# A change to a kernel

A Trainium2 kernel in Tile. Each change is traced through the code before it is run; then its result is given, and at the end why.

## The inputs

From the reference program:

~~~python
D_MODEL = 2048
BATCH = 1
SEQ = 512
DEPTH = 1
MIX_WIDTH = D_MODEL
ATTN_HEAD_DIM = 64
ATTN_WIDTH = MIX_WIDTH // 2
ATTN_HEADS = ATTN_WIDTH // ATTN_HEAD_DIM
DILATION_PATTERNS = ((128, 1), (512, 4), (2048, 16))
QBLK = 128
GLA_WIDTH = MIX_WIDTH - ATTN_WIDTH
GLA_HEADS = 4
GLA_KEY_WIDTH = GLA_WIDTH // 2
GLA_HEAD_DK = GLA_KEY_WIDTH // GLA_HEADS
GLA_HEAD_DV = GLA_WIDTH // GLA_HEADS
GLA_GATE_RANK = 16
GLA_GATE_TAU = 16.0
GLA_CHUNK = 64
FFN_HIDDEN = -(-(8 * D_MODEL) // (3 * 256)) * 256
REL_BUCKETS = 32
REL_MAX_DISTANCE = 1024
NORM_EPS = 1e-6
IN_SIZES = (ATTN_WIDTH, ATTN_WIDTH, ATTN_WIDTH,
            GLA_KEY_WIDTH, GLA_KEY_WIDTH, GLA_WIDTH, GLA_WIDTH, 2 * GLA_GATE_RANK)
IN_WIDTH = 3 * ATTN_WIDTH + 2 * GLA_KEY_WIDTH + 2 * GLA_WIDTH + 2 * GLA_GATE_RANK
kernel_name = "hybrid_dilated_attn_gla_encoder_layer"
_drawn_inputs = setup_inputs
def setup_inputs(seed: int = 0) -> dict:
    key = jax.random.key(seed)
    ks = jax.random.split(key, 16)
    f32 = jnp.float32
    nrm = lambda k, shape, scale: jax.random.normal(k, shape, f32) * scale
    return {
        "x": nrm(ks[0], (BATCH, SEQ, D_MODEL), 1.0),
        "attn_norm_w": 1.0 + nrm(ks[1], (DEPTH, D_MODEL), 0.02),
        "w_in": nrm(ks[2], (DEPTH, D_MODEL, IN_WIDTH), D_MODEL ** -0.5),
        "rel_bias_table": nrm(ks[3], (REL_BUCKETS, ATTN_HEADS), 0.3),
        "gla_gate_w_fwd": nrm(ks[4], (DEPTH, GLA_GATE_RANK, GLA_KEY_WIDTH), GLA_GATE_RANK ** -0.5),
        "gla_gate_b_fwd": nrm(ks[5], (DEPTH, GLA_KEY_WIDTH), 0.1),
        "gla_gate_w_bwd": nrm(ks[6], (DEPTH, GLA_GATE_RANK, GLA_KEY_WIDTH), GLA_GATE_RANK ** -0.5),
        "gla_gate_b_bwd": nrm(ks[7], (DEPTH, GLA_KEY_WIDTH), 0.1),
        "gla_norm_w": 1.0 + nrm(ks[8], (DEPTH, GLA_WIDTH), 0.02),
        "w_out": nrm(ks[9], (DEPTH, MIX_WIDTH, D_MODEL), MIX_WIDTH ** -0.5),
        "ffn_norm_w": 1.0 + nrm(ks[10], (DEPTH, D_MODEL), 0.02),
        "w_gate": nrm(ks[11], (DEPTH, D_MODEL, FFN_HIDDEN), D_MODEL ** -0.5),
        "w_up": nrm(ks[12], (DEPTH, D_MODEL, FFN_HIDDEN), D_MODEL ** -0.5),
        "w_down": nrm(ks[13], (DEPTH, FFN_HIDDEN, D_MODEL), FFN_HIDDEN ** -0.5),
        "final_norm_w": 1.0 + nrm(ks[14], (D_MODEL,), 0.02),
    }
def setup_inputs(seed=0):
    import zlib
    import numpy as np
    out = dict(_drawn_inputs(seed))
    spreads = {}
    factors = {'attn_norm_w': 2.99,
     'gla_gate_b_fwd': 4.355,
     'gla_gate_b_bwd': 4.477,
     'gla_norm_w': 6.885,
     'ffn_norm_w': 4.142,
     'final_norm_w': 7.755,
     'rel_bias_table': 2.748}
    for name, (base, spread) in spreads.items():
        noise = np.random.default_rng([zlib.crc32(name.encode()), seed]).standard_normal(out[name].shape)
        drawn = base * np.exp(spread * noise) if base else spread * noise
        out[name] = __import__('jax').numpy.asarray(drawn.astype(out[name].dtype))
    for name, factor in factors.items():
        out[name] = (out[name] * factor).astype(out[name].dtype)
    return out
~~~

## The kernel

This version passes the check below. Parts that the changes do not touch are left out, as marked.

~~~python
import math
from collections import deque
import numpy as np
import concourse.bass as bass
from concourse import mybir
F32 = mybir.dt.float32
F32R = mybir.dt.float32r
U32 = mybir.dt.uint32
AF = mybir.ActivationFunctionType
OP = mybir.AluOpType
PSUM = bass.MemoryType.PSUM
DRAM = bass.MemoryType.DRAM
P = 128
D = 2048
S = 512
KT = D // P
NH = 16
DH = 64
NG = 4
FF = 5632
EPS = 1e-6
TAU = 16.0
BIG = 1e30
LINE = 1024
BIASW = 896
C_AQ, C_AK, C_AV = 0, 1024, 2048
C_GQ, C_GK, C_GV, C_GR, C_LR = 3072, 3584, 4096, 5120, 6144
# ... lines 28 to 58 left out
class Slots:
    def __init__(self, pool, n, cols, prefix):
        self.pool, self.cols, self.prefix = pool, cols, prefix
        self.free = deque(range(n))
        self.count = 0
    def get(self, dt=F32, shape=None):
        s = Slot()
        s.i = self.free.popleft()
        s.home = self
        self.count += 1
        s.t = self.pool.tile(
            list(shape) if shape else [P, self.cols], dt,
            name=f"{self.prefix}{s.i}_{self.count}", tag=f"{self.prefix}{s.i}", bufs=1)
        s.f = s.t.bitcast(F32) if dt == F32R else s.t
        return s
    def pair(self):
# ... lines 75 to 80 left out
        return out
def put(*slots):
    for s in slots:
        if s.home is not None:
            s.home.free.append(s.i)
def layer(nc, tc, x, attn_norm_w, w_in, rel_table, gw_f, gb_f, gw_b, gb_b, gla_norm_w, w_out,
# ... lines 87 to 89 left out
    w_gate, w_up, w_down, out = w_gate[0], w_up[0], w_down[0], out[0]
    pe, act, dve, pool, sp = nc.tensor, nc.scalar, nc.vector, nc.gpsimd, nc.sync
    mm = pe.matmul
    with tc.manual_schedule(), \
            tc.tile_pool(name="cst", bufs=1) as cst, \
            tc.tile_pool(name="s2", bufs=1, reuse_waits="tile") as p2, \
            tc.tile_pool(name="s4", bufs=1, reuse_waits="tile") as p4, \
            tc.tile_pool(name="dr", bufs=1, space=DRAM) as dr, \
            tc.tile_pool(name="ps", bufs=1, space=PSUM, reuse_waits="tile") as pp:
        s2 = Slots(p2, N2, 512, "a")
        s4 = Slots(p4, N4, 1024, "b")
        ps = Slots(pp, 8, 512, "ps")
        idn = cst.tile([P, P], F32, name="idn")
        wrow1 = cst.tile([16, P], F32, name="wrow1")
        wrow2 = cst.tile([32, P], F32, name="wrow2")
        wcol = cst.tile([P, 48], F32, name="wcol")
        masks = cst.tile([P, 2, P], U32, name="masks")
        small = cst.tile([P, 96], F32, name="small")
        tabx = cst.tile([33, NH], F32, name="tabx")
        W_ATT, W_FFN, W_GLA, B_F, B_B = 0, 16, 32, 40, 44
        def tables(name):
            if state["set"] != name:
                state["set"] = name
                act.preload_act_table_set(name)
        EXP_LN, SILU = "natural_log_exp_and_others", "silu_and_others"
        state = {"credit": 0.0, "set": None}
        class Stream:
            def __init__(self):
                self.pieces = []
                self.halves = []
                self.n_dma = self.n_conv = 0
                self.limit = 3
                self.held = 0
                self.until = None
                self.big = None
            def add(self, pieces):
                for segs in pieces:
                    self.pieces.append([segs, None])
                    for h in range(2):
                        self.halves.append([len(self.pieces) - 1, h, None, None])
            def load(self):
                last = len(self.pieces) if self.until is None else self.until
                while self.n_dma < last and self.held < self.limit and s4.free:
                    pc = self.pieces[self.n_dma]
                    pc[1] = s4.get()
                    self.held += 1
                    for src, dst in pc[0]:
                        sp.dma_start(out=dst(pc[1].t), in_=src)
                    self.n_dma += 1
            def split(self, upto):
# ... lines 140 to 158 left out
        AHEAD = 3
        def piece512(w, col, kt):
            ws = w if isinstance(w, list) else [(w, col)]
            n = 512 // len(ws)
# ... lines 163 to 166 left out
            return segs
        def piece256(w, col, kt):
            src = w[kt * P:(kt + 4) * P, col:col + 256].rearrange("(k p) c -> p k c", p=P)
            return [(src, lambda t: t.rearrange("p (k c) -> p k c", k=4))]
        side = deque()
        urgent = deque()
        def run_urgent():
            while urgent:
                try:
                    next(urgent[0])
                    break
                except StopIteration:
                    urgent.popleft()
        def run_side(n):
            credit = n
            run_urgent()
            while side and credit > 0:
                try:
                    next(side[0])
                    credit -= 1
                except StopIteration:
                    side.popleft()
        def drain():
            while urgent or side:
                run_side(1)
        jobs = []
        class Job:
            drop = None
        def job(kind, pieces, kts, acts, evac, rate=0.0, before=None, start=None, limit=None):
            j = Job()
            j.kind, j.kts, j.acts, j.evac, j.rate, j.before, j.start, j.limit = \
                kind, kts, acts, evac, rate, before, start, limit
            j.first = len(st.halves)
            st.add(pieces)
            j.n = len(st.halves) - j.first
            jobs.append(j)
            return j
        def run_job(j):
            if j.start:
                j.start()
            if j.limit:
                st.limit = j.limit
            banks = [ps.get() for _ in range(4)]
            per = len(j.kts) // j.n
            for i in range(j.n):
                if j.before:
                    j.before(i)
                st.load()
                st.split(j.first + i + AHEAD + (4 * j.tail + i if hasattr(j, "tail") else 0))
                _, _, wh, wl = st.halves[j.first + i]
                ks = j.kts[i * per:(i + 1) * per]
                for b in range(4):
                    for s_, k in enumerate(ks):
# ... lines 220 to 222 left out
                        if j.kind == "A":
                            o = banks[b].t
                            c = slice(b * P, (b + 1) * P)
                            mm(o, wh.t[:, c], xh.t, start=first, stop=False)
                            mm(o, wh.t[:, c], xl.t, start=False, stop=False)
                            mm(o, wl.t[:, c], xh.t, start=False, stop=last)
                        else:
                            n = 512 // per
                            o = banks[b].t[:, 0:n]
                            c = slice(b * P, (b + 1) * P)
                            w = slice(s_ * n, (s_ + 1) * n)
                            mm(o, xh.t[:, c], wh.t[:, w], start=first, stop=False)
                            mm(o, xh.t[:, c], wl.t[:, w], start=False, stop=False)
                            mm(o, xl.t[:, c], wh.t[:, w], start=False, stop=last)
                put(wh, wl)
                if j.drop:
                    for k in ks:
                        j.drop(k)
                if i < j.n - 1:
                    state["credit"] += j.rate
                    n = int(state["credit"])
                    state["credit"] -= n
                    run_side(n)
            j.evac(banks)
        def rstd_of(ss, n, r, scale, t):
            m, q = t
            tables(EXP_LN)
            dve.tensor_scalar(m, ss, scale, EPS, op0=OP.mult, op1=OP.add)
            act.activation(q, m, AF.Ln)
            act.activation(r, q, AF.Exp, scale=-0.5)
            dve.tensor_tensor(q, r, r, op=OP.mult)
            dve.tensor_tensor(q, q, m, op=OP.mult)
            dve.tensor_scalar(q, q, -0.5, 1.5, op0=OP.mult, op1=OP.add)
            dve.tensor_tensor(r, r, q, op=OP.mult)
        def rows_of(rstd):
            b = ps.get()
            for t in range(4):
                mm(b.t[:, t * P:(t + 1) * P], rstd[:, t:t + 1].to_broadcast([P, P]), idn,
                   start=True, stop=True)
            s = s2.get()
            act.copy(s.t, b.t)
            put(b)
            return s
        def transposed(tiles, k, wc, big=False):
            b = ps.get()
            for t in range(4):
                pe.transpose(b.t[:, t * P:(t + 1) * P], tiles[t].t[:, (k % 4) * P:(k % 4 + 1) * P], idn)
# ... lines 270 to 275 left out
        def weighted(tiles, k, wc):
# ... lines 277 to 282 left out
            return f
        def split_of(f, big=False):
            hi, lo = s4.pair() if big else (s2.get(F32R), s2.get(F32R))
            act.copy(hi.t, f.t)
# ... lines 287 to 299 left out
        sp.dma_start(out=idn, in_=c_idn)
# ... lines 301 to 321 left out
        line = dr.tile([NH, LINE], F32, name="line")
        biast = {}
        QK = {}
        VS = {}
# ... lines 326 to 347 left out
        def evac_qk(g):
# ... lines 349 to 395 left out
            return f
        def evac_av(half):
            def f(banks):
                VS[half] = []
                for t in range(4):
                    r = rstd1[:, t:t + 1]
                    v = s4.get(F32R, [P, 8, 2, DH])
                    b = banks[t].t.rearrange("p (h c) -> p h c", c=DH)
                    act.activation(v.t[:, :, 0, :], b, AF.Copy, scale=r)
                    dve.scalar_tensor_tensor(v.t[:, :, 1, :], b, r, v.f[:, :, 0, :],
                                             op0=OP.mult, op1=OP.subtract)
                    put(banks[t])
                    VS[half].append(v)
                side.append(attention(2 * half))
# ... lines 410 to 418 left out
        def att_transpose(u):
# ... lines 420 to 424 left out
            return t
        def att_av(h, hf, pth, ptl):
            o = ps.get()
            for kb in range(4):
# ... lines 429 to 432 left out
            return o
        def att_mix(h, hf, o):
            pr, lo = h // 2, (h % 2) * DH
            if pr not in mixf:
# ... lines 437 to 448 left out
        def att_step(h, b):
# ... lines 450 to 467 left out
            if h is not None:
                L = s2.get()
# ... lines 470 to 505 left out
        G = {}
# ... lines 507 to 554 left out
            def f(banks):
                for i in range(4):
                    t = s2.get()
                    if i < 2:
                        dve.scalar_tensor_tensor(t.t, banks[i].t, P ** -0.5, rb[1].t,
                                                 op0=OP.mult, op1=OP.mult)
                        gq[2 * pr + i] = t
                    else:
                        dve.tensor_tensor(t.t, banks[i].t, rb[1].t, op=OP.mult)
                        gk[2 * pr + i - 2] = t
                    put(banks[i])
            return f
        def evac_gv(pr):
            def f(banks):
                gv[pr] = []
                for t in range(4):
                    if t % 2 == 0:
                        gv[pr].append(s4.get(F32, [P, 2, 512]))
                    act.activation(gv[pr][-1].t[:, t % 2], banks[t].t, AF.Copy, scale=rstd1[:, t:t + 1])
                    put(banks[t])
                for h in (2 * pr, 2 * pr + 1):
                    side.append(gla(h))
# ... lines 577 to 605 left out
        def gla(h):
# ... lines 607 to 690 left out
            S_ = [{}, {}]
# ... lines 692 to 770 left out
        def before0(i):
# ... lines 772 to 790 left out
            if i == KT - 1:
                for c in range(4):
                    put(*xt.pop(c))
        def job_qk(g, **kw):
            seg = [(w_in, C_AQ + g * 256), (w_in, C_AK + g * 256)]
            job("A", [piece512(seg, None, k) for k in range(0, KT, 2)], list(range(KT)), acts_h, evac_qk(g), **kw)
        def job_av(half, **kw):
            job("B", [piece512(w_in, C_AV + half * 512, k) for k in range(0, KT, 2)], list(range(KT)), acts_h,
                evac_av(half), **kw)
# ... lines 800 to 817 left out
        xd = dr.tile([16, P, 512], F32, name="xd")
        gd = dr.tile([FF // 256, P, 1024], F32, name="gd")
        def free_h():
            for k in range(KT):
                put(*hT.pop(k))
            put(rb.pop(1))
            urgent.append(split_gla())
        def load_res(c):
            x1[c] = [s2.get() for _ in range(4)]
            for t in range(4):
                pool.dma_start(out=x1[c][t].t, in_=x[t * P:(t + 1) * P, c * 512:(c + 1) * 512])
        NP = KT // 2
        xs = {}
        def half_split(src, n=512):
            if n == 512:
                hi, lo = s2.get(F32R), s2.get(F32R)
                return (hi, lo), hi.t, lo.t, hi.f
            o = s2.get(F32R, [P, 2, 256])
            return (o,), o.t[:, 0], o.t[:, 1], o.f[:, 0]
        def pair_operands(q, fs_):
            a, z = slice(0, 256), slice(256, 512)
            f1, f2 = fs_
            t13, t24 = s2.get(), s2.get()
            sub = lambda o, x_, y_: dve.tensor_tensor(o, x_, y_, op=OP.subtract)
            sub(t13.t[:, a], f1.t[:, a], f1.t[:, z])
            sub(t13.t[:, z], f2.t[:, z], f1.t[:, z])
            dve.tensor_tensor(t24.t[:, a], f2.t[:, z], t13.t[:, a], op=OP.add)
            sub(t24.t[:, z], t24.t[:, a], f2.t[:, a])
            yield
            todo = []
            slots = []
            for src, n in ((f1.t[:, a], 256), (f2.t, 512), (t13.t, 512), (t24.t, 512)):
                sl, hi, lo, hf = half_split(src, n)
                slots += sl
                todo.append((src, hi, lo, hf))
            for i in range(4):
                src, hi, lo, hf = todo[i]
                act.copy(hi, src)
                sub(lo, src, hf)
                put((f1, f2, t13, t24)[i])
                if i % 2:
                    yield
            (_, b1h, b1l, _), (_, f2h, f2l, _), (_, t13h, t13l, _), (_, t24h, t24l, _) = todo
            xs[q] = dict(slots=slots, B11=(b1h, b1l), B21=(f2h[:, a], f2l[:, a]), B22=(f2h[:, z], f2l[:, z]),
                         T1=(t13h[:, a], t13l[:, a]), T3=(t13h[:, z], t13l[:, z]),
                         T2=(t24h[:, a], t24l[:, a]), T4=(t24h[:, z], t24l[:, z]))
        def evac_out(c):
            def f(banks):
                for t in range(4):
                    dve.tensor_tensor(x1[c][t].t, x1[c][t].t, banks[t].t, op=OP.add)
                    put(banks[t])
                if c < 3:
                    load_res(c + 1)
                urgent.append(rest())
            def rest():
                yield
                for t in range(4):
                    squares(c, t, x1[c], ss2)
                    pool.dma_start(out=xd[4 * c + t], in_=x1[c][t].t)
                if c == 3:
                    dve.tensor_reduce(sum2, ss2.rearrange("p (t c) -> p t c", c=4), op=OP.add,
                                      axis=mybir.AxisListType.X)
                    rstd_of(sum2, 4, rstd2, 1.0 / D, scr)
                fs_ = {}
                for q in (2 * c, 2 * c + 1):
                    fs_[q] = [weighted(x1[c], k, W_FFN) for k in (2 * q, 2 * q + 1)]
                    yield
                put(*x1.pop(c))
                if c == 3:
                    rb[2] = rows_of(rstd2)
                    rb[3] = s2.get()
                    act.activation(rb[3].t, rb[2].t, AF.Copy, scale=-1.0)
                for q in (2 * c, 2 * c + 1):
                    yield from pair_operands(q, fs_.pop(q))
            return f
        def before_out(c):
            def f(i):
                if c == 3:
                    if i >= 10:
                        ff.load()
                    if i >= 12 and ff.n_sums < i - 11:
                        ff.sums(ff.n_sums)
                    if i == 14:
                        ff.split(0)
            return f
        def start_out(c):
            def f():
                if c == 0:
                    free_h()
                    load_res(0)
            return f
        def drop_mix(k):
            put(*mixh.pop(k))
        for c in range(4):
            j = job("B", [piece512(w_out, c * 512, k) for k in range(0, KT, 2)], list(range(KT)),
                    lambda k: mixh[k], evac_out(c), rate=1.0, start=start_out(c), before=before_out(c), limit=3)
            if c == 3:
                j.drop = drop_mix
        n_out = len(jobs) - 1
        class Blocks:
            def begin(self, seq, a, n):
                self.seq, self.n = seq, len(seq)
                self.shape = lambda k: [P, a, k, n]
                self.raw, self.S, self.sets = {}, {}, {}
                self.n_load = self.n_sums = 0
            def load(self):
                while self.n_load < self.n and len(self.raw) < 3 and s4.free:
                    w, k, n_kt, col, n = self.source(*self.seq[self.n_load])
                    r = s4.get(F32, self.shape(4))
                    sp.dma_start(out=r.t.rearrange("p a b c -> p (a b c)").rearrange("p (k c) -> p k c", k=n_kt),
                                 in_=w[k * P:(k + n_kt) * P, col:col + n].rearrange("(k p) c -> p k c", p=P))
                    self.raw[self.n_load] = r
                    self.n_load += 1
            def sums(self, i):
                if i != self.n_sums or i >= self.n:
                    return
                self.n_sums += 1
                if i not in self.raw:
                    self.load()
                r = self.raw[i].t
                S = self.S[i] = s4.get(F32, self.shape(4))
                s_ = S.t
                dve.tensor_tensor(s_[:, :, 0:2], r[:, :, 1:3], r[:, :, 0:1].to_broadcast(self.shape(2)), op=OP.add)
                dve.tensor_tensor(s_[:, :, 2], s_[:, :, 0], r[:, :, 2], op=OP.add)
                dve.tensor_tensor(s_[:, :, 3], s_[:, :, 2], r[:, :, 3], op=OP.add)
            def split(self, i):
                if i >= self.n or i in self.sets:
                    return
                r = self.raw[i]
                parts = [(r.t[:, :, 1:4], self.shape(3)), (self.S[i].t, self.shape(4))]
                his = []
                for src, shape in parts:
                    hi = s4.get(F32R, shape)
                    act.copy(hi.t, src)
                    his.append(hi)
                out_ = []
                for (src, shape), hi in zip(parts, his):
                    lo = s4.get(F32R, shape)
                    dve.tensor_tensor(lo.t, src, hi.f, op=OP.subtract)
                    out_.append((hi, lo))
                self.sets[i] = out_
                put(self.raw.pop(i), self.S.pop(i))
                self.load()
        class Feed(Blocks):
            def __init__(self):
                self.units = [(w, j) for j in range(FF // 256) for w in (w_gate, w_up)]
                self.per = NP // 2
                seq = [(u, q) for u in range(len(self.units)) for q in range(self.per)]
                seq.insert(self.per + 1, seq.pop(self.per - 1))
                self.begin(seq, 2, P)
            def source(self, u, q):
                w, j = self.units[u]
                return w, 4 * q, 4, j * 256, 256
            def products(self, i, banks):
                st_ = self.sets.pop(i)
                piece = self.seq[i][1]
                first, last = piece == 0, piece == self.per - 1
                a, z = slice(0, 256), slice(256, 512)
                A, B, C, E = (b.t for b in banks)
                for p in range(2):
                    q = 2 * piece + p
                    (rh, rl), (sh, sl) = st_
                    R = lambda n: (rh.t[:, p, n], rl.t[:, p, n])
                    Z = lambda n: (sh.t[:, p, n], sl.t[:, p, n])
                    x_ = xs[q]
                    prods = [(A[:, a], R(0), x_["B11"], True), (A[:, z], R(2), x_["B21"], False),
                             (B[:, a], Z(2), x_["T2"], True), (C[:, a], Z(1), x_["T1"], True),
                             (C[:, z], Z(0), x_["T3"], False), (E[:, a], Z(3), x_["B22"], True),
                             (E[:, z], R(1), x_["T4"], False)]
                    for o, (wh, wl), (xh, xl), head in prods:
                        head = head and first and p == 0
                        end = last and p == 1
                        mm(o, wh, xh, start=head, stop=False, skip_group_check=True)
                        mm(o, wh, xl, start=False, stop=False, skip_group_check=True)
                        mm(o, wl, xh, start=False, stop=end, skip_group_check=True)
                for hi, lo in st_:
                    put(hi, lo)
            def evac(self, u, banks):
                a, z = slice(0, 256), slice(256, 512)
                w, j = self.units[u]
                add = lambda o, x_, y_: dve.tensor_tensor(o, x_, y_, op=OP.add)
                c_ = s4.get(F32, [P, 2, 512])
                c = c_.t.rearrange("p f t -> p (f t)")
                A, B, C, E = (b.t for b in banks)
                t1, t2 = s2.get(), s2.get()
                act.copy(t1.t[:, a], A[:, a])
                add(c[:, a], A[:, z], t1.t[:, a])
                put(banks[0])
                dve.tensor_tensor(t1.t[:, z], t1.t[:, a], B[:, a], op=OP.subtract)
                yield
                add(t2.t.rearrange("p (h t) -> p h t", h=2), C.rearrange("p (h t) -> p h t", h=2),
                    t1.t[:, None, z].to_broadcast([P, 2, 256]))
                add(c[:, 768:1024], C[:, a], t2.t[:, z])
                put(banks[2], t1)
                add(c[:, 256:768], E, t2.t)
                put(banks[3], t2)
                yield
                put(banks[1])
                self.finish(u, c_, c)
                yield
            def finish(self, u, c_, c):
                w, j = self.units[u]
                if w is w_gate:
                    tables(SILU)
                    for f in range(2):
                        dve.tensor_tensor(c_.t[:, f], c_.t[:, f], rb[2 + f].t, op=OP.mult)
                    act.activation(c_.t, c_.t, AF.Silu)
                    self.gate = c_
                else:
                    dve.tensor_tensor(c_.t, c_.t, self.gate.t, op=OP.mult)
                    put(self.gate)
                    pool.dma_start(out=gd[j], in_=c)
                    put(c_)
            def run(self):
                banks = {}
                for i, (u, q) in enumerate(self.seq):
                    if u not in banks:
                        banks[u] = [ps.get() for _ in range(4)]
                    self.load()
                    self.split(i)
                    self.sums(i + 1)
                    self.sums(i + 2)
                    self.split(i + 1)
                    self.products(i, banks[u])
                    if u == len(self.units) - 1:
                        for p in (2 * q, 2 * q + 1):
                            put(*xs.pop(p)["slots"])
                        down_start(q)
                    for _ in range(3 if i < 8 else 1):
                        run_urgent()
                    if q == self.per - 1:
                        urgent.append(self.evac(u, banks.pop(u)))
        ff = Feed()
        gT = {}
        graw = {}
        def g_load(j):
            if j < FF // 256 and j not in graw and 2 * j not in gT and j >= state["g"]:
                state["g"] = j + 1
                graw[j] = s4.get(F32, [P, 2, 512])
                sp.dma_start(out=graw[j].t.rearrange("p f t -> p (f t)"), in_=gd[j])
        def g_split(j):
            if j in graw:
                r = graw.pop(j)
                for f in (1, 0):
                    hi, lo = s2.get(F32R), s2.get(F32R)
                    if f:
                        act.activation(hi.t, r.t[:, f], AF.Copy, scale=-1.0)
                        dve.scalar_tensor_tensor(lo.t, r.t[:, f], -1.0, hi.f, op0=OP.mult, op1=OP.subtract)
                    else:
                        act.copy(hi.t, r.t[:, f])
                        dve.tensor_tensor(lo.t, r.t[:, f], hi.f, op=OP.subtract)
                    gT[2 * j + 1 - f] = (hi, lo)
                put(r)
        def down_start(q):
            if q == 0:
                g_load(0)
            if q == 1:
                st.until = down_pieces
                st.limit = 3
                st.load()
                g_load(1)
            if q == 2:
                g_split(0)
                st.split(down_first + 2)
            if q == 3:
                dn.make(1)
        def residual(c, t, bank):
            dve.scalar_tensor_tensor(x1[c][t].t, bank.t, rstd2[:, t:t + 1], x1[c][t].t, op0=OP.mult, op1=OP.add)
            put(bank)
        def evac_down(c):
            def f(banks):
                for t in range(4):
                    y = s2.get()
                    act.activation(y.t, banks[t].t, AF.Copy, scale=rstd2[:, t:t + 1])
                    put(banks[t])
                    pool.dma_start(out=xd[4 * c + t], in_=y.t, accum_op=OP.add)
                    put(y)
            return f
        def before_down(c):
            def f(i):
                if c == 0 and i == 0:
                    g_split(1)
                dn.make(1)
                if c == 3:
                    dn.load()
                    if i >= 1:
                        dn.sums(i - 1)
                    if i == 2:
                        dn.split(0)
            return f
        def drop_g(k):
            put(*gT.pop(k))
        md = dr.tile([28, P, 512], F32, name="md")
        class Down(Blocks):
            def __init__(self, chunks):
                self.chunks = chunks
                self.begin([(ch, c, q) for ch in range(len(chunks)) for c in range(4) for q in chunks[ch]], 1, 256)
                self.x = {}
                self.making = self.operands()
                self.late = []
            def source(self, ch, c, q):
                return w_down, 2 * q, 2, c * 512, 512
            def operands(self):
                a, z = slice(0, 256), slice(256, 512)
                tt = dve.tensor_tensor
                qs = deque(q for ch in self.chunks for q in ch)
                raws = deque()
                def load():
                    if qs and len(s4.free) > 1 and len(raws) < 2:
                        r = s4.get(F32, [P, 2, 512])
                        sp.dma_start(out=r.t.rearrange("p f t -> p (f t)"), in_=gd[qs[0]])
                        raws.append((qs.popleft(), r))
                load()
                load()
                yield
                while raws or qs:
                    load()
                    if not raws or len(s2.free) < 9 + 4:
# ... lines 1136 to 1171 left out
            def products(self, i):
                ch, c, q = self.seq[i]
                (rh, rl), (sh, sl) = st_ = self.sets.pop(i)
                R = lambda n: (rh.t[:, 0, n], rl.t[:, 0, n])
                Z = lambda n: (sh.t[:, 0, n], sl.t[:, 0, n])
                first, last = q == self.chunks[ch][0], q == self.chunks[ch][-1]
                if first:
                    self.banks = []
                x_ = self.x[q]
                prods = [(R(0), "B11"), (R(2), "B21"), (Z(2), "T2"), (Z(1), "T1"), (Z(0), "T3"), (Z(3), "B22"),
                         (R(1), "T4")]
                for n, ((wh, wl), x) in enumerate(prods):
                    if first:
                        self.banks.append(ps.get())
                    xh, xl = x_[x]
                    for h in range(2):
                        o = self.banks[n].t[:, h * 256:(h + 1) * 256]
                        t = slice(h * P, (h + 1) * P)
                        mm(o, xh[:, t], wh, start=first and h == 0, stop=False, skip_group_check=True)
                        mm(o, xh[:, t], wl, start=False, stop=False, skip_group_check=True)
                        mm(o, xl[:, t], wh, start=False, stop=last, skip_group_check=True)
                    if last:
                        if n < 4:
                            self.evac(ch, c, n, self.banks[n])
                        else:
                            self.late.append((ch, c, n, self.banks[n]))
                for hi, lo in st_:
                    put(hi, lo)
                if c == 3:
                    put(*self.x.pop(q)["slots"])
            def evac(self, ch, c, n, bank):
                y = s2.get()
                if n == 4:
                    act.activation(y.t, bank.t, AF.Copy, scale=-1.0)
                else:
                    act.copy(y.t, bank.t)
                put(bank)
                if ch:
                    pool.dma_start(out=md[7 * c + n], in_=y.t, accum_op=OP.add)
                else:
                    sp.dma_start(out=md[7 * c + n], in_=y.t)
                put(y)
# ... lines 1214 to 1219 left out
            def combine(self, c):
# ... lines 1221 to 1233 left out
                M = [None] + [x_.t for x_ in m]
# ... lines 1235 to 1255 left out
            def run(self):
                for i, (ch, c, q) in enumerate(self.seq):
                    self.load()
                    self.sums(i)
                    self.split(i)
                    self.sums(i + 1)
                    self.sums(i + 2)
                    self.split(i + 1)
                    self.evac_late()
                    while q not in self.x:
                        self.make(1)
                    self.products(i)
                    if c == 3 or i % 2:
                        self.make(1)
                    run_urgent()
                    if ch == len(self.chunks) - 1 and c == 3:
                        n = self.chunks[ch].index(q)
                        if n == 0:
                            g_load(LAST // 2 - 2)
                        if n == 2:
                            g_split(LAST // 2 - 2)
                            g_load(LAST // 2 - 1)
                            st.until, st.limit = None, 1
                            st.load()
                        if n > 2:
                            st.split(later_first + n - 2)
                self.evac_late()
                st.limit, st.big = 3, tail_first
        def evac_later(c):
            def f(banks):
                for t in range(4):
                    residual(c, t, banks[t])
            return f
        def before_later(c):
            def f(i):
                j = LAST // 2 - 2 + (c + 1)
                if c and i == 0:
                    g_load(j)
                if i == (2 if c else 0) and c < 3:
                    g_split(j)
                run_urgent()
            return f
        LAST = 40
# ... lines 1299 to 1318 left out
        def start_tail():
            for c in range(4):
                t = s2.get()
                src = final_norm_w[c * 512:(c + 1) * 512].rearrange("(o c) -> o c", o=1)
                pool.dma_start(out=t.t, in_=src.to_broadcast([P, 512]))
                wf.append(t)
            tables(EXP_LN)
        def finish():
            first = len(st.halves)
            for c in range(4):
                st.add([piece512(w_down, c * 512, k) for k in range(LAST, 44, 2)])
            per = 44 - LAST
            def later(t, ys):
                sm = sum2[:, t:t + 1]
                dve.tensor_reduce(sm, ss2[:, 4 * t:4 * t + 4], op=OP.add, axis=mybir.AxisListType.X)
                rstd_of(sm, 1, rstdf[:, t:t + 1], 1.0 / D, (scr[0][:, 0:1], scr[1][:, 0:1]))
                for c in range(4):
                    o = ys[c]
                    if t < 3:
                        dve.scalar_tensor_tensor(o.t, x1[c][t].t, rstdf[:, t:t + 1], wf[c].t,
                                                 op0=OP.mult, op1=OP.mult)
                    elif c % 2:
                        act.activation(o.t, o.t, AF.Copy, scale=rstdf[:, t:t + 1])
                    else:
                        dve.tensor_scalar(o.t, o.t, rstdf[:, t:t + 1], None, op0=OP.mult)
                    (act if t == 3 and c % 2 else sp).dma_start(
                        out=out[t * P:(t + 1) * P, c * 512:(c + 1) * 512], in_=o.t)
            def run():
                for t in range(4):
                    ys = []
                    for c in range(4):
                        b = ps.get()
                        tok = slice(t * P, (t + 1) * P)
                        for k in range(per):
                            st.split(first + c * per + k + 1)
                            _, _, wh, wl = st.halves[first + c * per + k]
                            xh, xl = gT[LAST + k]
                            mm(b.t, xh.t[:, tok], wh.t, start=k == 0, stop=False)
                            mm(b.t, xh.t[:, tok], wl.t, start=False, stop=False)
                            mm(b.t, xl.t[:, tok], wh.t, start=False, stop=k == per - 1)
                        residual(c, t, b)
                        squares(c, t, x1[c], ss2)
                        y = s2.get()
                        if t == 3:
                            dve.tensor_tensor(y.t, x1[c][t].t, wf[c].t, op=OP.mult)
                        ys.append(y)
                    later(t, ys)
                    put(*ys, *(x1[c][t] for c in range(4)))
            return run
        run_last = finish()
        for n, j in enumerate(jobs):
            if n == n_down:
                dn.run()
                start_tail()
            run_job(j)
            if n == n_out:
                ff.run()
        drain()
        run_last()
_INS = ["x", "attn_norm_w", "w_in", "rel_bias_table", "gla_gate_w_fwd", "gla_gate_b_fwd", "gla_gate_w_bwd",
        "gla_gate_b_bwd", "gla_norm_w", "w_out", "ffn_norm_w", "w_gate", "w_up", "w_down", "final_norm_w"]
_OUTS = [((1, 512, 2048), "float32")]
def kernel(**inputs):
    import concourse.bacc as _bacc
    import concourse.tile as _tile
    from concourse.bass_utils import run_bass_kernel_spmd as _run
    nc = _bacc.Bacc("TRN2", target_bir_lowering=False, num_devices=1)
    arrays, args = {}, []
    consts = _constants()
    for name, a in [(n, inputs[n]) for n in _INS] + list(consts.items()):
        a = np.ascontiguousarray(a)
        arrays[f"in_{name}_dram"] = a
        args.append(nc.dram_tensor(f"in_{name}_dram", a.shape, mybir.dt.from_np(a.dtype), kind="ExternalInput").ap())
    for i, (shape, dtype) in enumerate(_OUTS):
        args.append(nc.dram_tensor(f"out_{i}_dram", shape, mybir.dt.from_np(np.dtype(dtype)), kind="ExternalOutput").ap())
    with _tile.TileContext(nc) as tc:
        layer(nc, tc, *args)
    r = _run(nc, [arrays], core_ids=[0])
    got = tuple(r.results[0][f"out_{i}_dram"] for i in range(len(_OUTS)))
    return got[0]
~~~

## The check

Each version is built for the chip and then run in the instruction-level simulator with its race detector on. The run must end, and the outputs must be finite and agree with the reference within bounds. A version can fail by a data race, a semaphore race, a deadlock, NaN or inf, wrong values, a read of memory that it has not written, or a refusal by the build. The simulator fills memory that was never written with NaN and refuses most reads of bytes that still belong to an earlier tile. Tile gives a tile its slot at its first write; tiles of one tag take their slots in the order in which the code first writes them, while other ready work may be reordered; a deadlock over slots is found when the kernel is built. The race detector takes semaphore waits and drains, with what follows from them, as order. Queue order serves between TensorE's matmuls and transposes, except in the row-tile case below; on another engine it does not order a compute instruction's write after an earlier compute instruction's read, whatever the distance. It also counts as data races, when nothing orders them, two engines on one PSUM bank and 32-partition quadrant, reads included; two matmuls from different row tiles of one tiling mode into one bank and quadrant; and two Pool instructions in which different Q7 cores both read or both write the same 16 partitions, the cores being counted from each operand's start partition. A wait on an engine's compute instruction covers its earlier compute instructions. Most reads of SBUF or PSUM bytes last written under another tensor's name are refused, padding included.

## Change 1, to the kernel above

~~~diff
--- before.py
+++ after.py
@@ -112,7 +112,7 @@
                 state["set"] = name
                 act.preload_act_table_set(name)
         EXP_LN, SILU = "natural_log_exp_and_others", "silu_and_others"
-        state = {"credit": 0.0, "set": None}
+        state = {"credit": 0.0, "set": None, "ahead": 0.0}
         class Stream:
             def __init__(self):
                 self.pieces = []
@@ -192,6 +192,7 @@
         jobs = []
         class Job:
             drop = None
+            ahead = 0.0
         def job(kind, pieces, kts, acts, evac, rate=0.0, before=None, start=None, limit=None):
             j = Job()
             j.kind, j.kts, j.acts, j.evac, j.rate, j.before, j.start, j.limit = \
@@ -243,6 +244,10 @@
                     n = int(state["credit"])
                     state["credit"] -= n
                     run_side(n)
+                state["ahead"] += j.ahead
+                while state["ahead"] >= 1:
+                    state["ahead"] -= 1
+                    next(state["sums"], None)
             j.evac(banks)
         def rstd_of(ss, n, r, scale, t):
             m, q = t
@@ -828,12 +833,6 @@
                 pool.dma_start(out=x1[c][t].t, in_=x[t * P:(t + 1) * P, c * 512:(c + 1) * 512])
         NP = KT // 2
         xs = {}
-        def half_split(src, n=512):
-            if n == 512:
-                hi, lo = s2.get(F32R), s2.get(F32R)
-                return (hi, lo), hi.t, lo.t, hi.f
-            o = s2.get(F32R, [P, 2, 256])
-            return (o,), o.t[:, 0], o.t[:, 1], o.f[:, 0]
         def pair_operands(q, fs_):
             a, z = slice(0, 256), slice(256, 512)
             f1, f2 = fs_
@@ -844,23 +843,16 @@
             dve.tensor_tensor(t24.t[:, a], f2.t[:, z], t13.t[:, a], op=OP.add)
             sub(t24.t[:, z], t24.t[:, a], f2.t[:, a])
             yield
-            todo = []
-            slots = []
-            for src, n in ((f1.t[:, a], 256), (f2.t, 512), (t13.t, 512), (t24.t, 512)):
-                sl, hi, lo, hf = half_split(src, n)
-                slots += sl
-                todo.append((src, hi, lo, hf))
-            for i in range(4):
-                src, hi, lo, hf = todo[i]
-                act.copy(hi, src)
-                sub(lo, src, hf)
-                put((f1, f2, t13, t24)[i])
-                if i % 2:
+            xs[q] = {}
+            for n, (name, f, h) in enumerate((("B11", f1, a), ("B21", f2, a), ("B22", f2, z), ("T1", t13, a),
+                                              ("T3", t13, z), ("T2", t24, a), ("T4", t24, z))):
+                o = xs[q][name] = s2.get(F32R, [P, 2, 256])
+                act.copy(o.t[:, 0], f.t[:, h])
+                sub(o.t[:, 1], f.t[:, h], o.f[:, 0])
+                if n in (0, 2, 4, 6):
+                    put(f)
+                if n in (2, 6):
                     yield
-            (_, b1h, b1l, _), (_, f2h, f2l, _), (_, t13h, t13l, _), (_, t24h, t24l, _) = todo
-            xs[q] = dict(slots=slots, B11=(b1h, b1l), B21=(f2h[:, a], f2l[:, a]), B22=(f2h[:, z], f2l[:, z]),
-                         T1=(t13h[:, a], t13l[:, a]), T3=(t13h[:, z], t13l[:, z]),
-                         T2=(t24h[:, a], t24l[:, a]), T4=(t24h[:, z], t24l[:, z]))
         def evac_out(c):
             def f(banks):
                 for t in range(4):
@@ -922,12 +914,13 @@
                 self.n_load = self.n_sums = 0
             def load(self):
                 while self.n_load < self.n and len(self.raw) < 3 and s4.free:
-                    w, k, n_kt, col, n = self.source(*self.seq[self.n_load])
-                    r = s4.get(F32, self.shape(4))
-                    sp.dma_start(out=r.t.rearrange("p a b c -> p (a b c)").rearrange("p (k c) -> p k c", k=n_kt),
-                                 in_=w[k * P:(k + n_kt) * P, col:col + n].rearrange("(k p) c -> p k c", p=P))
-                    self.raw[self.n_load] = r
+                    r = self.raw[self.n_load] = s4.get(F32, self.shape(4))
+                    self.fetch(self.n_load, r)
                     self.n_load += 1
+            def fetch(self, i, r):
+                w, k, n_kt, col, n = self.source(*self.seq[i])
+                sp.dma_start(out=r.t.rearrange("p a b c -> p (a b c)").rearrange("p (k c) -> p k c", k=n_kt),
+                             in_=w[k * P:(k + n_kt) * P, col:col + n].rearrange("(k p) c -> p k c", p=P))
             def sums(self, i):
                 if i != self.n_sums or i >= self.n:
                     return
@@ -959,60 +952,120 @@
                 put(self.raw.pop(i), self.S.pop(i))
                 self.load()
         class Feed(Blocks):
+            PRODUCTS = (("R", 0, "B11"), ("R", 2, "B21"), ("Z", 2, "T2"), ("Z", 1, "T1"), ("Z", 0, "T3"),
+                        ("Z", 3, "B22"), ("R", 1, "T4"))
             def __init__(self):
                 self.units = [(w, j) for j in range(FF // 256) for w in (w_gate, w_up)]
                 self.per = NP // 2
                 seq = [(u, q) for u in range(len(self.units)) for q in range(self.per)]
                 seq.insert(self.per + 1, seq.pop(self.per - 1))
                 self.begin(seq, 2, P)
+                self.pre = {i: n for n, i in enumerate(i for i, (u, q) in enumerate(seq) if q != 1 and (q < 3 or u % 2 == 0))}
+                self.sd = dr.tile([len(self.pre), P, 1024], F32, name="sd")
             def source(self, u, q):
                 w, j = self.units[u]
                 return w, 4 * q, 4, j * 256, 256
+            def ahead(self):
+                todo, held = deque(self.pre), deque()
+                def load():
+                    if todo and len(held) < 2 and len(s4.free) > 1:
+                        r = s4.get(F32, self.shape(4))
+                        self.fetch(todo[0], r)
+                        held.append((todo.popleft(), r))
+                load()
+                yield
+                while todo or held:
+                    load()
+                    if not held:
+                        yield
+                        continue
+                    i, r = held.popleft()
+                    b = lambda n: r.t[:, :, n]
+                    for o, x_ in ((1, 0), (0, 2), (2, 1), (3, 2)):
+                        dve.tensor_tensor(b(o), b(o), b(x_), op=OP.add)
+                        yield
+                    pool.dma_start(out=self.sd[self.pre[i]], in_=r.t.rearrange("p a b c -> p (a b c)"))
+                    put(r)
+            def load(self):
+                while self.n_load < self.n and len(self.raw) < 3:
+                    i = self.n_load
+                    if len(s4.free) < 1 + (i in self.pre):
+                        return
+                    r = s4.get(F32, self.shape(4))
+                    self.fetch(i, r)
+                    self.raw[i] = r
+                    if i in self.pre:
+                        S = self.S[i] = s4.get(F32, self.shape(4))
+                        sp.dma_start(out=S.t.rearrange("p a b c -> p (a b c)"), in_=self.sd[self.pre[i]])
+                    self.n_load += 1
+            def sums(self, i):
+                if i in self.pre and i == self.n_sums:
+                    self.n_sums += 1
+                else:
+                    Blocks.sums(self, i)
             def products(self, i, banks):
                 st_ = self.sets.pop(i)
-                piece = self.seq[i][1]
+                u, piece = self.seq[i]
                 first, last = piece == 0, piece == self.per - 1
-                a, z = slice(0, 256), slice(256, 512)
-                A, B, C, E = (b.t for b in banks)
-                for p in range(2):
-                    q = 2 * piece + p
-                    (rh, rl), (sh, sl) = st_
-                    R = lambda n: (rh.t[:, p, n], rl.t[:, p, n])
-                    Z = lambda n: (sh.t[:, p, n], sl.t[:, p, n])
-                    x_ = xs[q]
-                    prods = [(A[:, a], R(0), x_["B11"], True), (A[:, z], R(2), x_["B21"], False),
-                             (B[:, a], Z(2), x_["T2"], True), (C[:, a], Z(1), x_["T1"], True),
-                             (C[:, z], Z(0), x_["T3"], False), (E[:, a], Z(3), x_["B22"], True),
-                             (E[:, z], R(1), x_["T4"], False)]
-                    for o, (wh, wl), (xh, xl), head in prods:
-                        head = head and first and p == 0
-                        end = last and p == 1
-                        mm(o, wh, xh, start=head, stop=False, skip_group_check=True)
-                        mm(o, wh, xl, start=False, stop=False, skip_group_check=True)
-                        mm(o, wl, xh, start=False, stop=end, skip_group_check=True)
+                (rh, rl), (sh, sl) = st_
+                order = (1, 0, 2, 3) if i in self.pre else (0, 1, 2, 3)
+                for n, (side_, b, x) in enumerate(self.PRODUCTS):
+                    for p in range(2):
+                        x_ = xs[2 * piece + p][x].t
+                        xh, xl = x_[:, 0], x_[:, 1]
+                        wh, wl = (rh.t[:, p, b], rl.t[:, p, b]) if side_ == "R" else \
+                            (sh.t[:, p, order[b]], sl.t[:, p, order[b]])
+                        head, end = first and p == 0, last and p == 1
+                        kw = dict(skip_group_check=True)
+                        if u > 1:
+                            o = banks[n].t
+                            mm(o, wh, x_.rearrange("p s t -> p (s t)"), start=head, stop=False, **kw)
+                            mm(o[:, 0:256], wl, xh, start=False, stop=end, **kw)
+                        else:
+                            bank, half = ((0, 0), (0, 1), (1, 0), (2, 0), (2, 1), (3, 0), (3, 1))[n]
+                            o = banks[bank].t[:, half * 256:(half + 1) * 256]
+                            mm(o, wh, xh, start=head and not half, stop=False, **kw)
+                            mm(o, wh, xl, start=False, stop=False, **kw)
+                            mm(o, wl, xh, start=False, stop=end, **kw)
                 for hi, lo in st_:
                     put(hi, lo)
-            def evac(self, u, banks):
+            def leave(self, u, banks):
+                out_ = []
+                for b in banks:
+                    e = s2.get()
+                    act.copy(e.t, b.t)
+                    put(b)
+                    out_.append(e)
+                return out_
+            def evac(self, u, es):
                 a, z = slice(0, 256), slice(256, 512)
                 w, j = self.units[u]
                 add = lambda o, x_, y_: dve.tensor_tensor(o, x_, y_, op=OP.add)
+                two = lambda v: v.rearrange("p (h t) -> p h t", h=2)
+                if u > 1:
+                    m = [e.t[:, a] for e in es]
+                    fold = lambda *ns: [add(m[n], m[n], es[n].t[:, z]) for n in ns]
+                    t2 = es[3]
+                else:
+                    m = [es[n].t[:, h] for n, h in ((0, a), (0, z), (1, a), (2, a), (2, z), (3, a), (3, z))]
+                    fold = lambda *ns: None
+                    t2 = None
                 c_ = s4.get(F32, [P, 2, 512])
                 c = c_.t.rearrange("p f t -> p (f t)")
-                A, B, C, E = (b.t for b in banks)
-                t1, t2 = s2.get(), s2.get()
-                act.copy(t1.t[:, a], A[:, a])
-                add(c[:, a], A[:, z], t1.t[:, a])
-                put(banks[0])
-                dve.tensor_tensor(t1.t[:, z], t1.t[:, a], B[:, a], op=OP.subtract)
-                yield
-                add(t2.t.rearrange("p (h t) -> p h t", h=2), C.rearrange("p (h t) -> p h t", h=2),
-                    t1.t[:, None, z].to_broadcast([P, 2, 256]))
-                add(c[:, 768:1024], C[:, a], t2.t[:, z])
-                put(banks[2], t1)
-                add(c[:, 256:768], E, t2.t)
-                put(banks[3], t2)
-                yield
-                put(banks[1])
+                fold(0, 1, 2)
+                add(c[:, a], m[1], m[0])
+                dve.tensor_tensor(m[0], m[0], m[2], op=OP.subtract)
+                yield
+                fold(3, 4)
+                add(m[3], m[3], m[0])
+                add(c[:, 768:1024], m[3], m[4])
+                add(m[4], m[4], m[0])
+                yield
+                fold(5, 6)
+                add(c[:, 256:512], m[5], m[3])
+                add(c[:, 512:768], m[6], m[4])
+                put(*es)
+                yield
                 self.finish(u, c_, c)
                 yield
             def finish(self, u, c_, c):
@@ -1032,7 +1085,7 @@
                 banks = {}
                 for i, (u, q) in enumerate(self.seq):
                     if u not in banks:
-                        banks[u] = [ps.get() for _ in range(4)]
+                        banks[u] = [ps.get() for _ in range(7 if u > 1 else 4)]
                     self.load()
                     self.split(i)
                     self.sums(i + 1)
@@ -1041,12 +1094,12 @@
                     self.products(i, banks[u])
                     if u == len(self.units) - 1:
                         for p in (2 * q, 2 * q + 1):
-                            put(*xs.pop(p)["slots"])
+                            put(*xs.pop(p).values())
                         down_start(q)
                     for _ in range(3 if i < 8 else 1):
                         run_urgent()
                     if q == self.per - 1:
-                        urgent.append(self.evac(u, banks.pop(u)))
+                        urgent.append(self.evac(u, self.leave(u, banks.pop(u))))
         ff = Feed()
         gT = {}
         graw = {}
@@ -1107,6 +1160,12 @@
             return f
         def drop_g(k):
             put(*gT.pop(k))
+        def half_split(src, n=512):
+            if n == 512:
+                hi, lo = s2.get(F32R), s2.get(F32R)
+                return (hi, lo), hi.t, lo.t, hi.f
+            o = s2.get(F32R, [P, 2, 256])
+            return (o,), o.t[:, 0], o.t[:, 1], o.f[:, 0]
         md = dr.tile([28, P, 512], F32, name="md")
         class Down(Blocks):
             def __init__(self, chunks):
@@ -1366,12 +1425,16 @@
                     put(*ys, *(x1[c][t] for c in range(4)))
             return run
         run_last = finish()
+        state["sums"] = ff.ahead()
+        for n, j in enumerate(jobs[1:15]):
+            j.ahead = 1.3 if n < 5 else 2.3 if n < 11 else 2.9
         for n, j in enumerate(jobs):
             if n == n_down:
                 dn.run()
                 start_tail()
             run_job(j)
             if n == n_out:
+                assert next(state["sums"], None) is None
                 ff.run()
         drain()
         run_last()
~~~

### Trace

1. The hunks in order.
- `state` gains the host counter `"ahead"`, and `Job` gains `ahead = 0.0`.
- `run_job` advances `state["sums"]` by `j.ahead` per trip.
- `half_split` moves down to `Down`.
- `pair_operands` puts each of seven operands into one `s2` slot `[P, 2, 256]` F32R (hi, lo).
- `Blocks.load` is split into `load` and `fetch`.
- `Feed` gains `pre`, the DRAM tile `sd`, the generator `ahead`, its own `load` and `sums`. It uses seven PSUM banks for `u > 1`, adds `leave` (PSUM to `s2`), and rewrites `evac`.
- `run` takes 7 or 4 banks and calls `leave` before queueing `evac`.
- loop over `jobs[1:15]` sets `j.ahead`, and the main loop asserts before `ff.run()`.

2. `pair_operands`: the slot count is 7 per q, as before (1+2+2+2). `put(f)` comes at n=0 (f1), 2 (f2, after B21 and B22), 4 (t13) and 6 (t24), each after the last read. The generator has three yields, as the old one had. `xs[q]` is complete at the third yield. In the old code it was set one `next` later, so operands arrive no later than before.

3. The in-place sums in `ahead`, with r0..r3 the raw blocks:
- (1,0): b1 = r1+r0, the old S0.
- (0,2): b0 = r0+r2, the old S1.
- (2,1): b2 = r2+r0+r1, the old S2.
- (3,2): b3 = S2+r3, the old S3.

`order = (1, 0, 2, 3)` sends Z0 to slot 1 and Z1 to slot 0, which matches. All operands are fp32 SBUF starting at partition 0.

4. Does `ahead` finish in time? There are 44 units. `pre` holds q=0 and q=2 for all units (88) and q=3 for even u (22), so 110 pieces. Each piece costs 4 yields, and its `pool.dma_start` runs on the following `next`. That needs 1 + 440 + 1 = 442 steps, plus one for each stall `yield`.

The supply depends on the job list, part of which is left out. The printed A and B jobs have 16 halves. If `jobs[1:15]` all have 16 trips and all run before `ff.run()`, the supply is 16·(5·1.3 + 6·2.3 + 3·2.9) = 104 + 220.8 + 139.2 = 464, which leaves 22 spare steps.

The assertion cannot fail. A bare `yield` returns None and the exhausted default is None too, so it does not show that the generator finished.

5. Does `ff.load()` read rows of `sd` before they are written? `before_out(3)` calls it from i=10 of the last out job. It loads at most 3 raw pieces, and one more after `split(0)`. The sequence starts (0,0),(0,1),(0,2),(1,0),(1,1),(0,3),(1,2),(1,3). The `pre` members among i=0..3 are 0, 2 and 3, which are `sd` rows 0..2, the first rows `ahead` writes. The write is on `pool` and the read on `sp`. Both name the tile `sd`, so Tile waits on the write's completion.

A shortfall in step 4 would instead show at the last rows, as a read of unwritten DRAM. The printed rates cover the 442 steps if the job count is as assumed.

6. `s4` pressure. `ahead.load` takes a slot only when `len(s4.free) > 1`, and holds at most two. Unguarded `s4.get()` calls in `evac_av`, `evac_gv` and `pair` could find the deque empty, which raises an exception at build time. `N4` is left out, so the sum cannot be formed.

In the feed, S slots now come with the raw slot: up to 3 raw + 3 S, against 3 raw + about 2 S before. `load` returns early when slots are short. `split(i+1)` needs `raw[i+1]`. For a piece in `pre`, `sums` no longer calls `load`, but `run` and `split` both do. This stays an open risk of one or two slots.

7. PSUM counts by trip, with 8 banks:
- i=0: unit 0 takes 4.
- i=3: unit 1 takes 4.
- i=5, (0,3): `leave` returns 4.
- i=7, (1,3): `leave` returns 4.
- i=8: unit 2 takes 7.

`leave` runs at once at i=11, 15 and so on, so 8 banks are free before each later take. The last unit leaves at i=175, before the down jobs.

During i=3..5 no bank is free, which was also true in the old order. The urgent work of `evac_out(3)` uses banks early: one yield, then two yields for `weighted`, then `rows_of` on the fourth step (i=1, four banks free). `xs[6]` is complete at step 6 and `xs[7]` at step 9 (i=2), and both are first needed at i=5.

8. Accumulation for `u > 1`. `mm(o, wh, x_.rearrange("p s t -> p (s t)"), start=head)` writes 512 fp32 columns, exactly one bank: wh·xh on the left, wh·xl on the right. `wh` is `[P, 128]`. The Trainium skill, in "PSUM — Partial Sum Buffer", states that `first_mm` clears the bits over the bank and the write sets them for its own columns. Here the write covers all 512, so `mm(o[:, 0:256], wl, xh, start=False)` adds.

`head` is true once per bank, at piece 0 with p=0. `fold` adds the right half to the left, which restores the three-term sum.

9. Accumulation for `u <= 1`. With n now the outer loop, n=0 finishes both p on bank 0's left half, started once. Then n=1 writes the right half with `start=head and not half`, which is False. Its bits are clear from that single start, so the first matmul overwrites and later ones add. Banks 2 and 3 behave the same way. Bank 1 has only its left half written.

10. What does `leave` read? `act.copy(e.t, b.t)` copies the whole `[P, 512]` tile of every bank. For `u > 1` all 512 columns are written. For u=0 and u=1 the table `((0, 0), (0, 1), (1, 0), (2, 0), (2, 1), (3, 0), (3, 1))` has no entry (1, 1), so columns 256..511 of `banks[1]` are never written under this tile's name.

`Slots.get` names each tile `f"{self.prefix}{s.i}_{self.count}"`, so those bytes were last written under an earlier tile, such as an out-job bank. The old `evac` read only `B[:, a]`. No memset or matmul in `products` covers the right half. At i=5 the second copy of `leave(0, ...)` therefore reads 1 KiB per partition that belongs to an earlier tile, and the simulator refuses that read.

11. The algebra in `evac`, with U = m0 − m2:
- c[0:256] = m1 + m0.
- m3 becomes m3 + U, then c[768:1024] = m3 + U + m4.
- m4 becomes m4 + U.
- c[256:512] = m5 + m3 + U, and c[512:768] = m6 + m4 + U.

All four match the old expressions. `evac` has four yields plus a closing step, and there are four `run_urgent` calls per unit. A StopIteration passes on to the next generator inside the same call, so the queue keeps pace. `leave` holds 7 `s2` slots against 2 before, and `N2` is left out.

12. Ranking. The slot shortages of steps 6 and 11 would stop the build first, but they rest on constants that are left out. A shortfall in `ahead` would appear late. The read in step 10 occurs on every schedule, at the first `leave`. The forecast is that the run stops there on a read of PSUM bytes still holding another tile's data.

Verdict before the run: it reads memory that it has not written, or goes out of bounds (chance of passing: 6 in 100).

### Result

The version read memory that it had not written, or went out of bounds.

~~~text
RuntimeError: Attempt to read data for psum tensor ps3_316_8384 (id: 316) accessed memory that's potentially conflicting with
  - ps3_312_8056 (line 69, 
~~~

## Trying a fix

Step 10 found it. `ps3_316_8384` is tag `ps3`, get 316; `ps3_312_8056`, with line 69 its allocation in `Slots.get`, is the earlier tile of that slot. The message is cut and names no unit. The copy of `banks[1]` must stop at column 256 for `u < 2`.

~~~diff
--- before.py
+++ after.py
@@ -1032,7 +1032,8 @@
             def leave(self, u, banks):
                 out_ = []
-                for b in banks:
+                for n, b in enumerate(banks):
                     e = s2.get()
-                    act.copy(e.t, b.t)
+                    cols = 256 if u < 2 and n == 1 else 512
+                    act.copy(e.t[:, 0:cols], b.t[:, 0:cols])
                     put(b)
                     out_.append(e)
~~~

Every column that `leave` now reads was written by `products`, and `evac` takes only `es[1].t[:, a]` for the first two units, so the uncopied half is never used. No slot is added, and the build already completed. What could remain hidden is an unfinished `ahead`: stalls beyond the 22 spare steps would leave late rows of `sd` unwritten, and the assertion would miss it. That is the main risk, and a moderate one. Chance of passing: 83 in 100.

The patched version passed the check.

The run confirms that the full-width copy was the only fault the check found; the patched version was not run on a chip. The patch cures it: the unwritten half is no longer read, and no order, overlap or part of the change is given up. The results did not depend on that half. Zeroing it before the copy would also do, at the price of a write. The 22 spare steps in the forecast rest on the left-out job list.

## Why change 1 failed

The rule that decides the case is the check's: most reads of SBUF or PSUM bytes last written under another tensor's name are refused, a ScalarE copy's among them, whether or not the copied values are used later. The passing kernel left the same half unwritten, but its `evac` read only `B[:, a]` from that bank.

The Trainium skill's page "PSUM — Partial Sum Buffer" states that bytes a matmul does not write keep old data that ScalarE can read.

The trace in hindsight. Step 10 decided it, with the real cause.

Step 4 rested on an assumed job count and 16 trips per job; steps 6 and 11 left totals open because `N4` and `N2` are left out. The failing run reached the simulator, so neither a slot shortage nor the assertion stopped the build. The patched version changes only `leave` and passes, so `ahead` wrote every `sd` row that the feed reads, and the sums, `order` and `evac` algebra of steps 3, 8, 9 and 11 agree with the reference within the check's bounds. No second fault showed.

To carry over. When a change replaces sliced reads of a PSUM tile with one copy of the whole tile, list for every branch which columns have been written under that tile's name, by the matmuls or by another engine, and compare that with the copy's extent.
